# A change to a kernel

A Trainium2 kernel in raw Bass. Each change is traced through the code before it is run; then its result is given, and at the end why.

## The inputs

From the reference program:

~~~python
D_MODEL = 1024
BATCH = 1
SEQ = 512
DEPTH = 1
GRID_W = 64
CTX_LEN = 256
NA_HEADS = 8
NA_HEAD_DIM = 64
NA_WIDTH = NA_HEADS * NA_HEAD_DIM
NA_KH = 8
NA_KW = 16
NA_QB_W = 16
NA_KB_W = NA_QB_W + NA_KW
NA_NCB = GRID_W // NA_QB_W
HG_HEADS = 4
HG_DK = 128
HG_WIDTH = HG_HEADS * HG_DK
HG_CHUNK = 64
MIX_WIDTH = NA_WIDTH + HG_WIDTH
IN_COLS = 3 * NA_WIDTH + 5 * HG_WIDTH
PEER_HEADS = 8
PEER_NKEYS = 128
PEER_EXPERTS = PEER_NKEYS * PEER_NKEYS
PEER_TOPK = 16
PEER_DQ = 256
PEER_BLOCK = 128
N_MOD = 6
EPS = 1e-6
DEPTH_2 = 2
BLOCK = 128
RET_HEADS = 4
RET_DIM = 128
SB_HEADS = 8
SB_DIM = 64
DIFF_HEADS = 8
DIFF_DIM = 64
REL_BUCKETS = 32
REL_MAX_DIST = 128
D_FF = 2816
CONV_W = 3
ALPHA = (2 * DEPTH_2) ** 0.25
BETA = (8 * DEPTH_2) ** -0.25
LN_EPS = 1e-5
ROPE_BASE = 10000.0
RET_W = RET_HEADS * RET_DIM
SB_W = SB_HEADS * SB_DIM
EVEN_IN = 4 * RET_W + 3 * SB_W
EVEN_SPLITS = [RET_W, 2 * RET_W, 3 * RET_W, 4 * RET_W, 4 * RET_W + SB_W, 4 * RET_W + 2 * SB_W]
def setup_inputs(seed=0):
    out = dict(first_inputs(seed))
    for name, value in second_inputs(seed + 1).items():
        if name != "x":
            out[name + "_2"] = value
    return out
def setup_inputs(seed=0):
    import zlib
    import numpy as np
    out = dict(_drawn_inputs(seed))
    spreads = {}
    factors = {'b_mod': 4.555,
     'norm1': 4.495,
     'norm2': 13.128,
     'na_rpb': 8.0,
     'hg_lb': 4.556,
     'hg_norm': 5.717,
     'lam_q1_2': 8.0,
     'lam_k1_2': 8.0,
     'lam_q2_2': 42.44,
     'lam_k2_2': 33.528,
     'subln_g_2': 27.516,
     'conv_b_2': 6.339}
    for name, (base, spread) in spreads.items():
        noise = np.random.default_rng([zlib.crc32(name.encode()), seed]).standard_normal(out[name].shape)
        drawn = base * np.exp(spread * noise) if base else spread * noise
        out[name] = jnp.asarray(drawn.astype(out[name].dtype))
    for name, factor in factors.items():
        out[name] = (out[name] * factor).astype(out[name].dtype)
    return out
~~~

## The kernel

This version passes the check below. Parts that the changes do not touch are left out, as marked.

~~~python
# ... lines 1 to 4 stand in the diff
F32 = mybir.dt.float32
F32R = mybir.dt.float32r
U32 = mybir.dt.uint32
U8 = mybir.dt.uint8
ALU = mybir.AluOpType
ACT = mybir.ActivationFunctionType
AX = mybir.AxisListType
P = 128
D = 1024
KT = D // P
S = 512
C = 256
GRID_W, ROWS = 64, 8
NA_HEADS, NA_KH, NA_KW, QB, KB = 8, 8, 16, 16, 32
NCB = GRID_W // QB
KC0 = [min(max(QB * b - NA_KW // 2, 0), GRID_W - KB) for b in range(NCB)]
DR, DC = 2 * NA_KH - 1, 2 * NA_KW - 1
BIAS_W = KB + QB
HG_HEADS, HG_UNIT = 4, 128
PEER_HEADS, NKEYS, TOPK = 8, 128, 16
SLOTS = PEER_HEADS * TOPK
TT = S // P
RET_HEADS, SB_HEADS, DIFF_HEADS = 4, 8, 8
D_FF = 2816
FT = D_FF // P
DEPTH_2 = 2
ALPHA = (2 * DEPTH_2) ** 0.25
LAM_INIT = 0.8 - 0.6 * float(np.exp(-0.3 * 1))
EPS, LN_EPS = 1e-6, 1e-5
MASKED = -1e30
LN_EXP, SILU = "natural_log_exp_and_others", "silu_and_others"
BLK = 8
NSLOT = 4
NROW = 8
PARTS = [(0, 16 * a, 16 * b) for a, b in ((0, 1), (1, 2), (2, 4), (4, 8))] + [(j, 0, SLOTS) for j in range(1, TT)]
EXP_AT = [0, 4, 16, 36, 94, 184, 312]
EARLY, EARLY_IN_WQ, EARLY_FROM = 24, 20, 5
LAST = SLOTS * (TT - 1)
# ... lines 43 to 50 stand in the diff
            ("up0", 2 * FT), ("down0", FT),
            ("dq", 8), ("dk", 8), ("dv", 8), ("out_o", 8), ("up1", 2 * FT), ("down1", FT)]
FIRST, NCHUNK = {}, 0
# ... lines 54 to 71 stand in the diff
SPLIT_FROM, _n = {}, 0
for _name, _tiles in [("h1", KT), ("hc", KT), ("mix1", KT), ("h2", KT), ("x2", 2 * KT), ("mix2", KT), ("x3", KT), ("x4", KT),
                      ("mix3", KT), ("x5", KT)]:
    SPLIT_FROM[_name] = _n
    _n += _tiles
NORM_FROM = {name: KT * j for j, name in enumerate(("h1", "hc", "h2", "x3", "x4", "x5", "out"))}
PARAMS = [("norm1", KT), ("norm2", KT), ("norm_f", KT), ("b_mod", 48), ("hg_lb", 16), ("hg_norm", HG_HEADS),
          ("conv_w", 2 * 3 * 2 * FT), ("conv_b", 2 * 2 * FT), ("ln1_g", 2 * KT), ("ln1_b", 2 * KT),
          ("ln2_g", 2 * KT), ("ln2_b", 2 * KT), ("sub_g", 1), ("lam", 4), ("cc", 2 * KT),
          ("eps", 1), ("ln_eps", 1), ("one", 1), ("iota", TOPK), ("na_mask", NCB * KB)]
PCOL, NPAR = {}, 0
for _name, _n in PARAMS:
    PCOL[_name] = (NPAR, _n)
    NPAR += _n
def build(nc, t):
    ctx = ExitStack()
    place = {}
    with ctx:
        def sb(name, shape, dt=F32):
            x = ctx.enter_context(nc.sbuf_tensor(name, shape, dt))
            n = int(np.prod(shape[1:])) * (1 if dt == U8 else 4)
            place[name] = (nc.sbuf_base - n, list(shape))
            return x
        def over(name, dt, shape=None, column=0):
            offset, whole = place[name]
            return nc.alloc_sbuf_tensor_at(f"{name}_{'r' if dt == F32R else 'f'}{column}", shape or whole, dt,
                                           offset=offset + 4 * column)
        def sem(name):
            return ctx.enter_context(nc.semaphore(name))
        RING = sb("RING", [P, NSLOT, BLK * P])
        RHI = sb("RHI", [P, NSLOT, BLK * P], F32R)
        XL, XC = sb("XL", [P, KT, S]), sb("XC", [P, KT, C])
        HL, HC = sb("HL", [P, KT, S]), sb("HC", [P, KT, C])
        AR = sb("AR", [P, 30720])
        PAR = sb("PAR", [P, NPAR])
        IDN, ONES = sb("IDN", [P, P]), sb("ONES", [P, P])
        IDN_R = sb("IDN_R", [P, P], F32R)
        MOD = sb("MOD", [P, 48, 2])
        CS = sb("CS", [P, 2 * KT + 30])
        A1, A2 = sb("A1", [P, KT, 2]), sb("A2", [P, KT])
        STAT = sb("STAT", [P, S])
        SMALL = sb("SMALL", [P, 256])
        RLO, HL_R, HC_R, XC_R = (over(n, F32R) for n in ("RING", "HL", "HC", "XC"))
        RHI_F = over("RHI", F32)
        PS = ctx.enter_context(nc.psum_tensor("PS", [P, 8 * 512], F32))
        PEER_UV = nc.dram_tensor("peer_uv", (NKEYS * NKEYS, 2 * D), F32, kind="Internal").ap()
        def bank(b, a=0, n=512):
            return PS[:, b * 512 + a:b * 512 + a + n]
        def ar(a, n):
            return AR[:, a:a + n]
        def par(name):
            a, n = PCOL[name]
            return PAR[:, a:a + n]
        s_in = sem("inputs_landed")
        w_landed = [sem(f"chunk_landed{j}") for j in range(NSLOT)]
        chunk_used = sem("chunk_used")
        phase = sem("phase_done")
        dve_step, act_step, pool_step = sem("vector_step"), sem("scalar_step"), sem("gpsimd_step")
        w_high, w_split = sem("chunk_high_parts"), sem("chunk_split")
        x_split = sem("activations_split")
        norm_out = sem("norm_out")
        s_out = [sem(f"output_written{j}") for j in range(KT // 2)]
        def barrier(eng, n):
            eng.drain().then_inc(phase, 1)
            eng.wait_ge(phase, 4 * n)
        def passing(eng, n):
            eng.drain().then_inc(phase, 1)
        class Steps:
            def __init__(self, eng, s):
                self.eng, self.s, self.n = eng, s, 0
            def done(self, ins):
                ins.then_inc(self.s, 1)
                self.n += 1
            def wait(self):
                self.eng.wait_ge(self.s, self.n)
        def weights(pe, c):
            pe.wait_ge(w_landed[c % NSLOT], 16 * (c // NSLOT + 1))
        def part(ring, c, a, n):
            return ring[:, c % NSLOT, a:a + n]
        def three_passes(out, stationary, moving, pe, start, stop):
# ... lines 152 to 181 left out
        def rotary(eng, steps, src, dst, tmp):
# ... lines 183 to 186 left out
            for y, c1, c2, op in ((y1, cos, sin, ALU.subtract), (y2, sin, cos, ALU.add)):
                eng.tensor_tensor(ta, x1, c1, ALU.mult)
                steps.done(eng.tensor_tensor(tb, x2, c2, ALU.mult))
                steps.wait()
                steps.done(eng.tensor_tensor(y, ta, tb, op))
# ... lines 192 to 197 left out
        def grow(d, lv, cols):
            m, half = 1 << (lv - 1), (1 << lv) - 1
            q, k, f = (x[:, cols if x is not QE[d] else slice(0, 2048)].rearrange("p (n x) -> p n x", x=2 * m)
# ... lines 201 to 209 left out
        BT = EW.rearrange("p (h k m) -> p h k m", h=NA_HEADS, k=NA_KH)
# ... lines 211 to 219 left out
        NA_STEPS = NA_HEADS // 2 * NCB
# ... lines 221 to 224 left out
        LEVELS, NEAR_LEVELS = 8, 6
        SS = [x.rearrange("p (h n v) -> p h n v", h=HG_HEADS, n=TT) for x in (XCF, HCF)]
        EB = [SMALL[:, 128 + 24 * d:152 + 24 * d] for d in range(2)]
        HG_BLOCKS = (4, 5, 0, 1, 2, 3)
        LB, OML = SMALL[:, 176:184], SMALL[:, 184:192]
        HT = ar(0, 4096).rearrange("p (a b) -> p a b", a=TT)
        KEYS = ar(4096, 2048).rearrange("p (a b) -> p a b", a=16)
        Q2 = ar(6144, 2048).rearrange("p (a b) -> p a b", a=4)
        SCALL = ar(16384, 2048 * TT).rearrange("p (t a b) -> p t a b", t=TT, a=16)
        SC = [SCALL[:, j] for j in range(TT)]
        SC2 = ar(24576, 2048).rearrange("p (a b) -> p a b", a=16)
        V16 = ar(26624, 256).rearrange("p (a b) -> p a b", a=16)
        I16 = ar(26880, 256).bitcast(U32).rearrange("p (a b) -> p a b", a=16)
        I16F = ar(27136, 256)
        TOP = ar(27392, 128).rearrange("p (a b) -> p a b", a=8)
        POS, POSH, POSL = (ar(27520 + 128 * j, 128).bitcast(U32) for j in range(3))
        POSHF, POSLF, SEL1, SEL2, EXPV = (ar(27904 + 128 * j, 128) for j in range(5))
        SUMV = ar(28544, 8)
        IDX = XCF[:, 0:512].bitcast(U32)
        GATE, RAW, GA = XCF[:, 512:1024], XCF[:, 1024:1536], XCF[:, 1536:2048]
        ROWS_UV = [ar(4096 + 2 * D * j, 2 * D) for j in range(6)] + [
            RHI_F[:, 2 * j:2 * j + 2, :].rearrange("p a b -> p (a b)") for j in range(2)]
        SC2_FIRST = HCF[:, 0:1024].rearrange("p (a b) -> p a b", a=8)
        LATE_ROWS = [ar(16384 + 2 * D * j, 2 * D) for j in range(2)]
        WEIGHT = HCF[:, 1152:1664]
        EARLY_ROWS = [ar(28672, 2 * D), ar(24576, 2 * D), HLF[:, 0:2 * D], HLF[:, 2 * D:4 * D]]
        NEARLY = len(EARLY_ROWS)
        NSCALED = 6
        SCALED = [ar(28672 + D * j, D) for j in range(2)] + [HLF[:, D * j:D * j + D] for j in range(4)]
        four = lambda a: ar(a, 2048).rearrange("p (a b) -> p a b", a=4)
        RQ, RK, RG, SBQ, SBK, RV, SV, RQR, RKR = (four(2048 * j) for j in range(9))
        COS, SIN = ar(18432, 512), ar(18944, 512)
        DECAY = HLF[:, 2048:4096].rearrange("p (a b) -> p a b", a=4)
        PAST, NPAST, NTRI, NONE = (ar(19456 + 128 * j, 128) for j in range(4))
        SDEC = NP_
        RO = EW[:, 0:2048].rearrange("p (a b) -> p a b", a=4)
        RSQ = HLF[:, 0:2048].rearrange("p (a b) -> p a b", a=4)
        RST = HLF[:, 2048:4096].rearrange("p (a b) -> p a b", a=4)
        SBL, SBP = [HLF[:, 0:SBW], EW[:, 0:SBW]], [HLF[:, SBW:2 * SBW], EW[:, SBW:2 * SBW]]
        SBA = [HLF[:, 2 * SBW:3 * SBW], ar(14336, SBW), ar(14336 + SBW, SBW)]
        SBQ_TURNED, SBK_TURNED = (x.rearrange("p (a b) -> p a b", a=4) for x in (XCF, HCF))
        RT_BANKS = [(0, 1), (2, 7)]
        eight = lambda a: ar(a, 4096).rearrange("p (a b) -> p a b", a=8)
        DQL, DKL = over("AR", F32R, [P, KT, S], 0), over("AR", F32R, [P, KT, S], 4096)
        DK, STRIP = eight(4096), eight(12288)
        DQH = over("AR", F32R, [P, KT, S], 24576)
        DKH = [over("AR", F32R, [P, S], 28672 + S * h)[:] for h in range(4)] + [
            over("HL", F32R, [P, S], 3072 + S * h)[:] for h in range(2)] + [
            over("AR", F32R, [P, S], 16384 + S * h)[:] for h in (6, 7)]
        DLATE = 6
        MIX3S = parts_at(16384), parts_at(20480)
        DO = eight(20480)
        DV = ar(8192, 4096).rearrange("p (a b) -> p a b", a=TT)
        DP = [[x[:, a + 512 * r:a + 512 * r + 512] for r in range(2)] for x, a in ((HLF, 0), (HLF, 1024), (AR, 16384))]
        DWT = [HLF[:, 2048 + 512 * j:2560 + 512 * j] for j in range(2)]
        DNM, DRS, DRI = SMALL[:, 0:64], SMALL[:, 64:128], SMALL[:, 128:192]
        LAMS, NLAM, SUBG = SMALL[:, 192:198], SMALL[:, 198:199], SMALL[:, 199:200]
        DSS = DROOT = SMALL[:, 200:232]
        DJUNK = [STAT[:, P * j:P * j + P] for j in range(TT)]
        DBY_POOL = 7
        s_bt, s_hm, masks_ready = sem("bias_table_landed"), sem("level_masks_landed"), sem("level_masks_ready")
        s_keys, s_even, s_strip = sem("keys_landed"), sem("even_tables_landed"), sem("strips_landed")
        cs_ready, mod_ready = sem("silu_c_ready"), sem("modulation_ready")
        mod_rows, mod_turned = sem("modulation_rows"), sem("modulation_turned")
        par_in, cs_filled = sem("parameters_landed"), sem("silu_c_filled")
        ctx_sq, ctx_sum, ctx_root, ctx_scaled = sem("ctx_sq"), sem("ctx_sum"), sem("ctx_root"), sem("ctx_scaled")
        n1 = {"use": 0, **{k: sem(f"n1_{k}") for k in ("sq", "sum", "root", "scaled")}}
        rms_sems = {k: sem(f"rms_{k}") for k in ("res", "sq", "sum", "root", "scaled")}
        n2, nf = ({"use": j, **rms_sems} for j in range(2))
        ln_sems = {k: sem(f"ln_{k}") for k in ("res", "sq", "sum", "root", "scaled", "mean", "dev")}
        ln = [{"use": j, **ln_sems} for j in range(4)]
        seven_added = sem("seven_tiles_added")
        def after(eng, s, key, n, per):
            eng.wait_ge(s[key], s["use"] * per + n)
        v_turned, eye_ready = sem("v_turned"), sem("eye_ready")
        proj = [sem(f"proj{j}_evacuated") for j in range(3)]
        na = {k: sem(f"na_{k}") for k in ("bias", "s", "max", "exp", "p", "t", "pt", "av", "o", "inv")}
        lb_ready = sem("lower_bound_ready")
        hg = {k: sem(f"hg_{k}") for k in ("zero", "k", "q", "a", "grown", "near", "block", "context", "totals", "kt", "kz",
                                          "u", "state")}
# ... lines 305 to 311 stand in the diff
        row_scaled, scaled_used = sem("row_scaled"), sem("scaled_row_used")
        tile_added = sem("tile_added")
        strip_split = sem("strips_split")
        sb_turned = sem("stick_breaking_halves_turned")
        rt = {k: sem(f"rt_{k}") for k in ("s", "d", "av", "o", "sum", "dev", "sq", "var", "root")}
        sb_const = sem("sb_constants_ready")
        st = {k: sem(f"sb_{k}") for k in ("z", "l", "read", "sp", "w", "a", "o", "ev")}
        up_sems = {k: sem(f"up_{k}") for k in ("c", "half", "evac", "sg", "full", "high", "act", "down")}
        up = [{"use": l, **up_sems} for l in range(2)]
        df = {k: sem(f"df_{k}") for k in ("lam", "lams", "lame", "late", "s", "max", "exp", "w", "t", "wt", "av", "o",
# ... lines 322 to 330 stand in the diff
            return LATE_ROWS[n % NROW - 6] if n >= LAST and n % NROW >= 6 else ROWS_UV[n % NROW]
        def row_signal(n):
            return row_landed[n % NROW], 16 * (n // NROW + 1)
        def scaled_row(n):
            return row(n)[:, D:2 * D] if n < EARLY else SCALED[n % NSCALED]
        def sum_bank(tt, k):
            return bank(((4, 5), (3, 7))[tt % 2][k // 4], P * (k % 4), P)
        def norm_squares(g, k):
            n = (S - P, P)[g]
            return ar(n * k, n)
        nc_block = ctx.enter_context(nc.Block())
        @nc_block.sync
        def _(sp):
            sp.dma_start(PAR[:], t["par"]).then_inc(par_in, 16)
            sp.dma_start(XL[:], t["xl"]).then_inc(s_in, 16)
            sp.dma_start(XC[:], t["xc"]).then_inc(s_in, 16)
            sp.dma_start(IDN[:], t["ident"]).then_inc(s_in, 16)
            sp.dma_start(ONES[:], t["ones"]).then_inc(s_in, 16)
            for c in range(FIRST["rq"]):
# ... lines 350 to 357 stand in the diff
                    sp.dma_start(RING[:, j, :], t["wstream"][g * NSLOT + j]).then_inc(w_landed[j], 16)
            for j, s in enumerate(s_out):
                sp.wait_ge(norm_out, NORM_FROM["out"] + 2 * j + 2)
                sp.dma_start(t["out"][:, 2 * j:2 * j + 2], XL[:, 2 * j:2 * j + 2, :]).then_inc(s, 16)
            for s in s_out:
                sp.wait_ge(s, 16)
# ... lines 364 to 372 stand in the diff
                    if k >= 1:
                        ins = pool.tensor_tensor(STAT[:], STAT[:] if k >= 2 else x[:, 0, :], x[:, k, :], ALU.add)
# ... lines 375 to 383 stand in the diff
                pair, b = divmod(i // 2, NCB)
                h = 2 * pair + i % 2
# ... lines 386 to 395 stand in the diff
            pool.wait_ge(s_hm, 16)
            full = XCF.rearrange("p (d l x) -> p d l x", d=2, l=LEVELS)
            near = HM.rearrange("p (d l x) -> p d l x", d=2, l=NEAR_LEVELS)
            pool.wait_ge(na["bias"], 2 * NA_STEPS)
            for g in range(4):
                r = slice(32 * g, 32 * g + 32)
                pool.tensor_copy(near[r], full[r, :, 0:NEAR_LEVELS, r]).then_inc(masks_ready, 1)
# ... lines 403 to 408 stand in the diff
                pool.memset(AT[d], 0.0).then_inc(hg["zero"], 1)
# ... lines 410 to 415 stand in the diff
                    steps.wait()
                    ins = pool.tensor_tensor(total, total, by, ALU.mult)
                    if lv < LEVELS - 1:
# ... lines 419 to 436 stand in the diff
                    n = SLOTS * tt + j
                    if n == 2:
                        pool.wait_ge(ht_full, 2 * TT)
                    if n == EARLY:
                        pool.wait_ge(chunk_used, FIRST["wq"] + 16)
                        pool.wait_ge(pk_s, 16)
                    if NEARLY <= n < EARLY:
                        pool.wait_ge(scaled_used, n - NEARLY + 1)
                    if EARLY <= n < EARLY + NROW:
                        pool.wait_ge(dotted, n - NROW + 1)
                    if n >= EARLY + NROW:
                        pool.wait_ge(row_scaled, n - NROW + 1)
                    pool.indirect_dma_start(row(n), None, PEER_UV,
                                            bass.IndirectOffsetOnAxis(ap=IDX[:, n:n + 1], axis=0)
                                            ).then_inc(row_signal(n)[0], 16)
            pool.wait_ge(scaled_used, SLOTS * TT)
            for dst, name in ((COS, "cos"), (SIN, "sin"), (HLF[:, 2048:4096], "decay"), (ar(19456, 512), "sb_masks")):
                pool.dma_start(dst, t[name]).then_inc(s_even, 16)
            pool.wait_ge(proj[1], 8)
            pool.wait_ge(s_even, 64)
            rotary(pool, steps, RK, RKR, HCF)
            barrier(pool, 8)
            for src, turned in ((SBQ, SBQ_TURNED), (SBK, SBK_TURNED)):
                for r, to in zip(HALVES, HALVES[::-1]):
                    pool.dma_start(turned[to], src[r]).then_inc(sb_turned, 16)
            barrier(pool, 9)
            barrier(pool, 10)
            add_seven(ln[0], "res", XL)
            barrier(pool, 11)
            add_seven(ln[1], "res", XL)
            barrier(pool, 12)
            pool.dma_start(STRIP, t["strips"]).then_inc(s_strip, 16)
            barrier(pool, 13)
            for h in range(DBY_POOL):
                pool.wait_ge(df["root"], h + 1)
                for ib in range(TT):
                    o = DO[:, h, P * ib:P * ib + P]
                    ins = pool.tensor_scalar(o, o, DROOT[:, TT * h + ib:TT * h + ib + 1], None, ALU.mult)
                ins.then_inc(df["scaled"], 1)
            add_seven(ln[2], "res", XL)
            barrier(pool, 14)
            add_seven(ln[3], "res", XL)
        @nc_block.tensor
        def _(pe):
            def split(name, k):
                pe.wait_ge(x_split, SPLIT_FROM[name] + k + 1)
            def parts(c, k):
                return part(RHI, c, P * k, P), part(RLO, c, P * k, P)
            def tile(xs, k, cols=slice(None)):
                return [x[:, k, cols] for x in xs]
            def tiles(c, n, xs, name, to, free, base=0, xs2=None, to2=None, follow=None, lead=None, lag=2, led=False):
                together = 3 if base == 0 else 0
                if together and not led:
                    pe.wait_ge(w_split, nth_split(c + together - 1) + 1)
                for k in range(KT if together and not led else 0):
                    if lead is not None:
                        lead(k)
                    split(name, k)
                    for i in range(together):
                        mm = three_passes(to(i), parts(c + i, k), tile(xs, k), pe, k == 0, k == KT - 1)
                        if k == KT - 1:
                            mm.then_inc(chunk_used, 1)
                if together and follow is not None:
                    for i in range(together - lag):
                        follow(i)
                for i in range(together, n):
                    pe.wait_ge(w_split, nth_split(c + i) + 1)
                    b = base + i
                    if b >= 3:
                        if isinstance(free, dict):
                            after(pe, free, "res", b - 2, KT)
                        else:
                            pe.wait_ge(free, b - 2)
                    for k in range(KT):
                        mm = three_passes(to(b), parts(c + i, k), tile(xs, k), pe, k == 0, k == KT - 1)
                    if xs2 is not None:
                        for k in range(KT):
                            mm = three_passes(to2(b), parts(c + i, k), tile(xs2, k), pe, k == 0, k == KT - 1)
                    mm.then_inc(chunk_used, 1)
                    if follow is not None and i >= 2:
                        follow(i - lag)
                if follow is not None:
# ... lines 519 to 521 left out
            def token_tiles(c, stationary, first, free, base):
                if free is not None:
                    pe.wait_ge(free, base)
                for j in range(4):
                    pe.wait_ge(w_split, nth_split(c + j) + 1)
                    for i, (xs, cols) in enumerate(stationary):
# ... lines 528 to 531 left out
                    mm.then_inc(chunk_used, 1)
# ... lines 533 to 535 left out
            def total(b, src, ready, n=S, piece=None):
                for k in range(KT):
                    if piece is not None:
                        pe.wait_ge(ready, piece * (k + 1))
                    mm = pe.matmul(bank(b, 0, n), ONES[:], src[:, k, :], start=(k == 0), stop=(k == KT - 1))
                return mm
            def add_up(b, x, k, s, ready, total):
                after(pe, s, ready, k + 1, KT)
# ... lines 544 to 546 left out
            def with_seven(n, x, s, ready, total):
                def last(k):
# ... lines 549 to 552 left out
                    after(pe, s, ready, KT, KT)
                    pe.matmul(bank(6), ONES[:], x[:, k, :], start=False, stop=True).then_inc(s[total], 1)
                return last
            def rms(s):
                return with_seven(1, SQUARES, s, "sq", "sum")
            def mean(s):
                return with_seven(2 + s["use"], XL, s, "res", "mean")
            def variance(s):
                for k in range(KT):
                    add_up(7, SQUARES, k, s, "sq", "sum")
            def modulation(c, which, b):
# ... lines 564 to 569 left out
                mm.then_inc(chunk_used, len(which))
# ... lines 571 to 577 left out
            def keep_clock(b, n):
                for _ in range(n):
# ... lines 580 to 582 left out
            for i in range(0, 16, 2):
                modulation(FIRST["mod1"], (i, i + 1), 7)
                if i == 2:
                    pe.wait_ge(s_in, 64)
                    pe.wait_ge(n1["sq"], 1)
# ... lines 588 to 592 left out
            passing(pe, 1)
# ... lines 594 to 618 left out
            def na_scores(t):
                pair, b = divmod(t, NCB)
# ... lines 621 to 623 left out
                for x, r in enumerate(HALVES):
                    pe.matmul(bank(2 * (t % 2) + x, 256, 256), QT[r, pair, P * b:P * b + P], KC[r, pair, :],
                              start=True, stop=True)
                for x, r in enumerate(HALVES):
# ... lines 628 to 640 left out
            def na_values(t):
                pair, b = divmod(t, NCB)
# ... lines 643 to 645 left out
                for j, w in enumerate((2 * b, 2 * b + 1, 8, 9)):
                    for x, r in enumerate(HALVES):
# ... lines 648 to 660 left out
            made = iter(range(32))
            def modulate(n):
                for _ in range(n // 2):
                    i = next(made)
                    modulation(FIRST["mod2"], (i, next(made)), 6 + i // 16)
            def level(lv, d):
                pe.wait_ge(hg["k"], d + 1)
                if lv >= 1:
                    pe.wait_ge(hg["q"], d + 1)
                if lv >= 2:
                    pe.wait_ge(hg["grown"], 2 * (lv - 2) + d + 1)
                if 2 <= lv < LEVELS - 1:
                    pe.wait_ge(hg["near"], 2 * (lv - 2) + d + 1)
                if lv == LEVELS - 1 and d == 1:
                    pe.wait_ge(hg["block"], 5)
                q = QE[d] if lv else HQ
                if lv < NEAR_LEVELS:
                    blocks = [(32 * g, 32 * g, 32) for g in range(4)]
                else:
                    m = 1 << (lv - 1)
                    blocks = [(a, a + m, m) if d == 0 else (a + m, a, m) for a in range(0, P, 2 * m)]
                for u in range(16):
                    for a, b, m in blocks:
                        if lv < LEVELS - 1:
                            to = bank(2 * d + lv % 2, 32 * u, 32)
# ... lines 686 to 691 left out
            for lv in range(LEVELS):
                for d in range(2):
                    level(lv, d)
                    if lv < LEVELS - 2:
                        modulate(2)
            for d in range(2):
# ... lines 698 to 701 left out
                for n, b in enumerate(HG_BLOCKS):
# ... lines 703 to 718 left out
            passing(pe, 4)
# ... lines 720 to 730 left out
            for h in range(HG_HEADS):
                pe.wait_ge(ho["sq"], h + 1)
# ... lines 733 to 738 left out
            tiles(FIRST["out"], KT, MIXS, "mix1", main, n2, follow=rms(n2))
            passing(pe, 7)
# ... lines 741 to 775 left out
            def norm_sum(g):
                for k in range(KT):
                    after(pe, nf, "sq", KT * g + k + 1, KT)
# ... lines 779 to 781 left out
            def lead_rq(g, k):
                split("x2", KT * g + k)
                for i in range(3):
                    mm = three_passes(bank(i)[:, NORM_COLS[g]], parts(FIRST["rq"] + i, k), tile(X2S, k, NORM_COLS[g]), pe,
                                      k == 0, k == KT - 1)
                    if g == 1 and k == KT - 1:
                        mm.then_inc(chunk_used, 1)
            tiles(FIRST["wq"], 16, H2S, "h2", main, wq_evac, follow=key_scores, lag=1)
            for n in range(EARLY_IN_WQ, SLOTS * TT):
# ... lines 791 to 795 left out
                if n == LEAD_AT:
                    pe.wait_ge(w_split, nth_split(FIRST["rq"] + 2) + 1)
# ... lines 798 to 806 left out
            for name in ("rq", "rk", "rg", "sq", "sk"):
                b = tiles(FIRST[name], 4, X2S, "x2", main, free, b, led=name == "rq")
# ... lines 809 to 812 left out
            def rt_scores(t):
# ... lines 814 to 816 left out
                for x in range(2):
                    a = 2 * pair + x
                    for y, r in enumerate(HALVES):
# ... lines 820 to 842 left out
            for h in range(RET_HEADS):
                pe.wait_ge(rt["sq"], h + 1)
# ... lines 845 to 866 left out
            def sb_weights(h):
                pe.wait_ge(sb_const, 1)
                pe.wait_ge(st["sp"], h + 1)
# ... lines 870 to 887 left out
            def sb_values(p):
# ... lines 889 to 891 left out
                for n, (j, at, a, w) in enumerate(((0, 0, 0, 128), (0, 128, 512, 384), (1, 128, 128, 128),
                                                   (1, 256, 896, 256), (2, 256, 256, 128), (2, 384, 1152, 128),
                                                   (3, 384, 384, 128))):
                    for y, r in enumerate(HALVES):
# ... lines 896 to 913 left out
            passing(pe, 11)
            keep_clock(5, 15)
            def ffn(l):
                u, c0 = up[l], FIRST[f"up{l}"]
                pe.wait_ge(w_split, nth_split(c0 + 2) + 1)
                pe.wait_ge(u["evac"], 2 * FT * l + 3)
                for k in range(KT):
                    split(("x3", "x5")[l], k)
                    for j in range(3):
                        mm = three_passes(bank(j), parts(c0 + j, k), tile(XFS, k), pe, k == 0, k == KT - 1)
                        if k == KT - 1:
                            mm.then_inc(chunk_used, 1)
# ... lines 926 to 932 left out
                for k in range(KT):
                    if k >= 3:
                        after(pe, ln[2 * l + 1], "res", k - 2, KT)
                    for f in range(FT):
                        n = FT * k + f
                        if n % BLK == 0:
                            pe.wait_ge(w_split, nth_split(c + n // BLK) + 1)
                        mm = three_passes(bank(k % 3), parts(c + n // BLK, n % BLK), tile(FACTS, f), pe, f == 0,
                                          f == FT - 1)
                        if n % BLK == BLK - 1:
                            mm.then_inc(chunk_used, 1)
# ... lines 944 to 950 left out
            def weights_up(pe, u, c0, g, j):
                pe.wait_ge(w_split, g * BLK + (nth_split(c0 + j) + 1))
# ... lines 953 to 955 left out
                mm.then_inc(chunk_used, 1)
            ffn(0)
            passing(pe, 12)
# ... lines 959 to 972 left out
            def df_scores(i):
# ... lines 974 to 977 left out
                if ib == 0 and h >= DLATE:
                    pe.wait_ge(df["late"], h - DLATE + 1)
                q, k = slice(P * ib, P * ib + P), slice(0, n)
                to = [bank(2 * (i % 2) + x, 0, n) for x in range(2)]
                for x in range(2):
                    for m, y in enumerate(STRIPS):
# ... lines 984 to 1034 left out
            passing(pe, 14)
# ... lines 1036 to 1038 left out
        def _(act):
            steps = Steps(act, act_step)
            def chunk(c):
                act.wait_ge(chunk_used, c + 1)
# ... lines 1043 to 1046 left out
            def rms(s, gain, shift, to):
                act.preload_act_table_set(LN_EXP)
                for k in range(KT):
                    after(act, s, "res", k + 1, KT)
                    act.activation(ar(S * k, S), XL[:, k, :], ACT.Square).then_inc(s["sq"], 1)
                after(act, s, "sum", 1, 1)
                root(STAT[:], bank(6), 1.0 / D, "eps").then_inc(s["root"], 1)
# ... lines 1054 to 1058 left out
            def layer_norm(s, g, b):
                act.preload_act_table_set(LN_EXP)
                for k in range(KT):
                    after(act, s, "dev", k + 1, KT)
                    act.activation(ar(S * k, S), HL[:, k, :], ACT.Square).then_inc(s["sq"], 1)
                after(act, s, "sum", 1, 1)
                root(STAT[:], bank(7), 1.0 / D, "ln_eps").then_inc(s["root"], 1)
# ... lines 1066 to 1072 left out
            act.activation(SQ[:, 0:4096], XL[:].rearrange("p k s -> p (k s)"), ACT.Square).then_inc(n1["sq"], 1)
# ... lines 1074 to 1076 left out
            root(STAT[:], bank(0), 1.0 / D, "eps").then_inc(n1["root"], 1)
            act.wait_ge(ctx_sum, 1)
            root(SMALL[:], bank(1, 0, C), 1.0 / D, "eps").then_inc(ctx_root, 1)
# ... lines 1080 to 1091 left out
            for i in range(4):
                chunk(FIRST["q"] + i)
                done(act.activation(QT[:, i, :].rearrange("p (b r c) -> p r b c", b=NCB, r=ROWS),
                                    bank(b % 3).rearrange("p (r b c) -> p r b c", r=ROWS, b=NCB), ACT.Copy,
# ... lines 1096 to 1102 left out
            for i in range(4):
                chunk(FIRST["v"] + i)
                for w in range(NCB):
# ... lines 1106 to 1119 left out
            for d, name in enumerate(("zf", "zb")):
# ... lines 1121 to 1176 left out
            for d in range(2):
                act.wait_ge(hg["totals"], d + 1)
                for n, b in enumerate(HG_BLOCKS):
                    act.wait_ge(hg["kt"], 6 * d + n + 1)
                    act.activation(Z[d][:, 512 * b:512 * b + 512], bank(2 * d + n % 2), ACT.Copy).then_inc(hg["kz"], 1)
            passing(act, 4)
            barrier(act, 5)
            for h in range(HG_HEADS):
                act.wait_ge(ho["o"], h + 1)
                act.activation(HLF[:, 512 * h:512 * h + 512], bank(h), ACT.Copy)
                act.activation(HLF[:, 2048 + 512 * h:2560 + 512 * h], bank(h), ACT.Square).then_inc(ho["sq"], 1)
# ... lines 1188 to 1190 left out
            evacuate_rows(1, FIRST["mod2"], 6)
            evacuate_rows(2, FIRST["mod2"] + 16, 7)
            barrier(act, 6)
            rms(n2, lambda k: A2[:, k:k + 1], lambda k: MOD[:, 24 + k, 0:1], HL)
# ... lines 1195 to 1207 left out
            def scale_pair(n):
                if n in EXP_AT[1:]:
                    top_exp(EXP_AT.index(n))
                for i, (tt, lo, hi) in enumerate(PARTS):
# ... lines 1212 to 1219 left out
                for x in range(2):
# ... lines 1221 to 1223 left out
                    elif n >= EARLY:
                        act.wait_ge(scaled_used, n + x - NSCALED + 1)
                    act.activation(scaled_row(n + x), row(n + x)[:, D:2 * D], ACT.Copy,
                                   scale=WEIGHT[:, n + x:n + x + 1]).then_inc(row_scaled, 1)
            for i in range(16):
                chunk(FIRST["wq"] + i)
# ... lines 1230 to 1240 left out
            def norm_square(g):
                for k in range(KT):
                    after(act, nf, "res", KT * g + k + 1, KT)
                    act.activation(norm_squares(g, k), XL[:, k, NORM_COLS[g]], ACT.Square).then_inc(nf["sq"], 1)
            def norm_root(g):
                after(act, nf, "sum", g + 1, 1)
                root(STAT[:, NORM_COLS[g]], bank(6)[:, NORM_COLS[g]], 1.0 / D, "eps").then_inc(nf["root"], 1)
# ... lines 1248 to 1258 left out
            for name, dst, func, by in (("rq", RQ, ACT.Copy, 1.0), ("rk", RK, ACT.Copy, 1.0), ("rg", RG, ACT.Silu, 1.0),
                                        ("sq", SBQ, ACT.Copy, 0.125), ("sk", SBK, ACT.Copy, 1.0)):
# ... lines 1261 to 1273 left out
            for h in range(RET_HEADS):
                act.wait_ge(rt["dev"], h + 1)
                act.activation(RSQ[:, h, :], RO[:, h, :], ACT.Square).then_inc(rt["sq"], 1)
# ... lines 1277 to 1306 left out
            def ffn(l):
                u, cw, cb = up[l], PCOL["conv_w"][0] + 3 * 2 * FT * l, PCOL["conv_b"][0] + 2 * FT * l
                c0 = FIRST[f"up{l}"]
                def pair(g, j):
                    for x in (2 * j, 2 * j + 1):
                        act.wait_ge(chunk_used, g * BLK + (c0 + x + 1))
# ... lines 1313 to 1373 left out
        def _(dve):
            steps = Steps(dve, dve_step)
            def split_chunk(c, g=0, per=0):
                hi, lo, x = (r[:, c % NSLOT, :] for r in (RHI, RLO, RING))
                n = nth_split(c)
# ... lines 1379 to 1381 left out
                dve.tensor_tensor(lo, x, hi.bitcast(F32), ALU.subtract).then_inc(w_split, 1)
# ... lines 1383 to 1399 left out
            def finish(s, src, name, x, parts):
                after(dve, s, "root", 1, 1)
                for k in range(KT + 2):
                    if k < KT:
                        dve.tensor_tensor(HL[:, k, :], src[:, k, :], STAT[:], ALU.mult).then_inc(s["scaled"], 1)
                    if k >= 2 and name is not None:
# ... lines 1406 to 1408 left out
            def layer_norm(s, early, name, x, parts):
                after(dve, s, "mean", 1, 1)
                for k in range(KT):
                    dve.scalar_tensor_tensor(HL[:, k, :], bank(6), -1.0 / D, XL[:, k, :], ALU.mult,
# ... lines 1413 to 1457 left out
            for t in range(NA_STEPS + 3):
# ... lines 1459 to 1471 left out
                if t >= 3:
                    pair, b = divmod(t - 3, NCB)
# ... lines 1474 to 1482 left out
            def grow_state(d, lv):
                qs, q_by, ks, k_by, total, by = grow(d, lv, slice(0, 2048))
                dve.wait_ge(hg["a"], 2 * lv + d + 1)
# ... lines 1486 to 1488 left out
                if lv < NEAR_LEVELS:
                    take(d, lv)
                dve.wait_ge(hg["grown"], 2 * (lv - 1) + d + 1)
                steps.done(dve.tensor_tensor(total, total, by, ALU.mult))
            def take(d, lv):
                if lv >= 1:
                    dve.wait_ge(hg["near"], 2 * (lv - 1) + d + 1)
                mask = near[:, d, lv].unsqueeze(1).to_broadcast([P, 16, 32])
                to, src = (x.rearrange("p (u t) -> p u t", u=16) for x in (NEAR[d], bank(2 * d + lv % 2)))
# ... lines 1498 to 1503 left out
            for lv in range(LEVELS):
                for d in range(2):
                    if lv == 0:
                        dve.wait_ge(hg["zero"], d + 1)
                        dve.wait_ge(hg["a"], d + 1)
                        take(d, lv)
                    else:
                        grow_state(d, lv)
                    if lv == LEVELS - 1:
# ... lines 1513 to 1527 left out
            passing(dve, 4)
# ... lines 1529 to 1544 left out
            for k in range(KT):
                if k + ahead < KT:
                    split_chunk(FIRST["out"] + k + ahead)
                dve.wait_ge(chunk_used, FIRST["out"] + k + 1)
                dve.scalar_tensor_tensor(XL[:, k, :], bank(k % 3), MOD[:, 16 + k, 0:1], XL[:, k, :], ALU.mult,
                                         ALU.add).then_inc(n2["res"], 1)
            first_chunks("wq")
            normed(n2, "h2", HL, H2S)
            barrier(dve, 7)
            dots_made = [0]
            def dots(k):
                for n in range(dots_made[0], dots_made[0] + k):
                    dve.wait_ge(*row_signal(n))
                    u = row(n)[:, 0:D]
# ... lines 1559 to 1585 left out
            def best_pairs(i, between):
# ... lines 1587 to 1635 left out
                for x, e in enumerate((eq, eq2)):
# ... lines 1637 to 1645 left out
                dve.scalar_tensor_tensor(IDX[:, one], SEL1[:, cols], float(NKEYS), SEL2[:, cols], ALU.mult,
# ... lines 1647 to 1661 left out
            split_chunk(FIRST["wq"] + ahead)
            first_keys(0, range(2), nothing)
            split_chunk(FIRST["wq"] + ahead + 1)
            best_pairs(0, nothing)
            for c in range(ahead + 2, 16):
# ... lines 1667 to 1669 left out
                split_chunk(FIRST["wq"] + c)
# ... lines 1671 to 1715 left out
            for c in range(ahead):
                split_chunk(FIRST["rq"] + c)
# ... lines 1718 to 1723 left out
            chunks("rq", ahead)
# ... lines 1725 to 1729 left out
            for name in ("sq", "sk", "rv", "sv"):
# ... lines 1731 to 1757 left out
            for h in range(SB_HEADS):
# ... lines 1759 to 1768 left out
                split_tile(x, SBS[h % 2][0][:], SBS[h % 2][1][:], st["sp"])
# ... lines 1770 to 1774 left out
            def residual(s, c, n_chunks, split, tile_end, ready, *norm):
                for k in range(KT):
# ... lines 1777 to 1779 left out
                    ready(k)
# ... lines 1781 to 1783 left out
            def mix_out(name, s, *norm):
                c = FIRST[name]
                residual(s, c, KT, ahead, lambda k: k, lambda k: dve.wait_ge(chunk_used, c + k + 1), *norm)
            def ffn(l, *norm):
# ... lines 1788 to 1811 left out
                def ready(k):
                    last = FT * k + FT - 1
                    if last % BLK == BLK - 1:
                        dve.wait_ge(chunk_used, FIRST[f"down{l}"] + last // BLK + 1)
# ... lines 1816 to 1818 left out
                residual(ln[2 * l + 1], FIRST[f"down{l}"], FT, ahead, lambda k: (FT * k + FT - 1) // BLK, ready, *norm)
# ... lines 1820 to 1826 left out
            for c in range(16):
                split_chunk(FIRST["dq"] + c + ahead)
                dve.wait_ge(chunk_used, FIRST["dq"] + c + 1)
# ... lines 1830 to 1849 left out
            for i in range(n_df + 5):
# ... lines 1851 to 1874 left out
                if i % TT == 0 and 1 <= i // TT <= DIFF_HEADS - DLATE:
                    h = DLATE + i // TT - 1
                    split_tile(DK[:, h, :], DKH[h], DKL[:, h, :], df["late"])
# ... lines 1878 to 1904 left out
def constants():
# ... lines 1906 to 1909 left out
    for d in range(2):
        masks[:, d, 0] = np.eye(P)
        for lv in range(1, 8):
            m = 1 << (lv - 1)
            late = i // m % 2 == 1
            s_half, t_half = (~late, late) if d == 0 else (late, ~late)
            masks[:, d, lv] = (i[:, None] // (2 * m) == i[None, :] // (2 * m)) & s_half[:, None] & t_half[None, :]
    t["level_masks"] = masks.reshape(P, -1)
    na = np.zeros((ROWS, QB, NCB, KB), f)
    for b in range(NCB):
# ... lines 1920 to 1941 left out
def layout(a):
# ... lines 1943 to 1945 left out
    pairs = lambda w: w.reshape(D, 2, 2, 2, 64).transpose(0, 1, 3, 2, 4).reshape(D, 512)
    gated = lambda w: w.reshape(-1, 2, FT, P).swapaxes(1, 2).reshape(-1, 2 * D_FF)
    w_mod = a["w_mod"][0]
    stream = {"mod1": feature_chunks(w_mod[:, :2 * D]), "mod2": feature_chunks(w_mod[:, 2 * D:5 * D]),
              "mod3": feature_chunks(w_mod[:, 5 * D:]),
# ... lines 1951 to 1953 left out
              "out": feature_chunks(a["w_out"][0]), "wq": feature_chunks(a["peer_wq"][0]),
              "rq": feature_chunks(pairs(part(we, 0))), "rk": feature_chunks(pairs(part(we, 1))),
              "rv": token_chunks(part(we, 2)), "rg": feature_chunks(part(we, 3)),
              "sq": feature_chunks(part(we, 4)), "sk": feature_chunks(part(we, 5)), "sv": token_chunks(part(we, 6)),
              "out_e": feature_chunks(a["w_out_even_2"][0]),
              "dq": feature_chunks(wo[:, :D]), "dk": feature_chunks(wo[:, D:2 * D]),
              "dv": np.concatenate([token_chunks(wo[:, 2 * D + 512 * x:2 * D + 512 * x + 512]) for x in range(2)]),
# ... lines 1961 to 1966 left out
    for j, name in enumerate(("lam_q1_2", "lam_k1_2", "lam_q2_2", "lam_k2_2")):
# ... lines 1968 to 1981 left out
    return {"wstream": np.concatenate([stream[n] for n, _ in SECTIONS]),
            "par": np.concatenate([params[n] for n, _ in PARAMS], 1),
            "xl": tokens(a["x"][0]), "xc": tokens(a["ctx"][0]),
            "na_bias": bias, "keys": a["peer_keys"][0].reshape(16, NKEYS, P).transpose(2, 0, 1),
            "peer_u": a["peer_u"][0], "peer_v": a["peer_v"][0],
# ... lines 1987 to 1989 left out
def kernel(**inputs):
    import concourse.bacc as bacc
    from concourse.bass_utils import run_bass_kernel_spmd
# ... lines 1993 to 2000 left out
    return r.results[0]["out_x"].transpose(2, 1, 0).reshape(1, S, D)
~~~

## The check

Each version is built for the chip and then run in the instruction-level simulator with its race detector on. The run must end, and the outputs must be finite and agree with the reference within bounds. A version can fail by a data race, a semaphore race, a deadlock, NaN or inf, wrong values, a read of memory that it has not written, or a refusal by the build. The simulator fills memory that was never written with NaN and refuses most reads of bytes that still belong to an earlier tile.

## Change 1, to the kernel above

~~~diff
--- before.py
+++ after.py
@@ -1,4 +1,5 @@
 from contextlib import ExitStack
+from itertools import islice
 import concourse.bass as bass
 import numpy as np
 from concourse import mybir
@@ -43,8 +44,7 @@
 NORM_COLS = (slice(0, LAST // SLOTS * P), slice(LAST // SLOTS * P, S))
 ADD_AT, SQUARE_AT, SUM_AT, ROOT_AT, SCALE_AT, LEAD_AT = (LAST + a for a in (24, 40, 56, 64, 72, 96))
 COPY_ROWS = 256
-COPIES = 2 * NKEYS * NKEYS // COPY_ROWS
-POOL_COPIES = NA_HEADS // 2 * NCB + 12
+COPIES, IN_FLIGHT = 2 * NKEYS * NKEYS // COPY_ROWS, 3
 SECTIONS = [("mod1", 16), ("q", 4), ("k", 4), ("v", 4), ("hq", 4), ("zf", 4), ("zb", 4), ("i", 4), ("g", 4),
             ("mod2", 24), ("mod3", 8), ("out", 8), ("wq", 16),
             ("rq", 4), ("rk", 4), ("rg", 4), ("sq", 4), ("sk", 4), ("rv", 4), ("sv", 4), ("out_e", 8),
@@ -54,18 +54,6 @@
 for _name, _n in SECTIONS:
     FIRST[_name] = NCHUNK
     NCHUNK += _n
-COPIES_AFTER, _n = {}, 0
-for _c in range(FIRST["q"], FIRST["rq"]):
-    if _c < FIRST["q"] + 3:
-        _more = 0
-    elif _c < FIRST["mod2"]:
-        _more = 2 if _c % 2 == 0 or _c % 3 == 0 else 1
-    else:
-        _more = 2 if _c % 4 == 0 and _c < FIRST["out"] else int(_c < FIRST["wq"])
-        _more = 4 if _c == FIRST["wq"] + 3 else _more
-    COPIES_AFTER[_c] = range(_n, _n + _more)
-    _n += _more
-assert _n + POOL_COPIES == COPIES
 WHOLE = [(FIRST[_name], dict(SECTIONS)[_name]) for _name in ("mod1", "mod2", "mod3")]
 def nth_split(c):
     return c - sum(n for first, n in WHOLE if first < c)
@@ -305,7 +293,7 @@
         ho = {k: sem(f"ho_{k}") for k in ("o", "sq", "sum", "root")}
         wq_evac, ht_full, ht_evac = sem("wq_evacuated"), sem("ht_full"), sem("ht_evacuated")
         pk_s, pk_sc, pk_top, pk_exp, pk_idx = (sem(f"pk_{k}") for k in ("s", "sc", "top", "exp", "idx"))
-        uv_copied, uv_copied_late = sem("peer_uv_copied"), sem("peer_uv_copied_late")
+        uv_copied = [sem(f"peer_uv_copied{j}") for j in range(IN_FLIGHT)]
         row_landed = [sem(f"row_landed{j}") for j in range(NROW)]
         dotted = sem("rows_dotted")
         gelu, weight_ready, gate_ready = sem("gelu"), sem("weight_ready"), sem("gate_ready")
@@ -322,9 +310,9 @@
                                           "squares", "root", "scaled", "scaled_last", "turned")}
         dv_evac = sem("dv_evacuated")
         SQUARES = ar(0, 4096).rearrange("p (k s) -> p k s", k=KT)
-        def copy_rows(eng, i, done):
+        def copy_rows(pool, i):
             rows, x = slice(COPY_ROWS * (i // 2), COPY_ROWS * (i // 2 + 1)), i % 2
-            eng.dma_start(PEER_UV[rows, D * x:D * x + D], t[("peer_u", "peer_v")[x]][rows]).then_inc(done, 16)
+            pool.dma_start(PEER_UV[rows, D * x:D * x + D], t[("peer_u", "peer_v")[x]][rows]).then_inc(uv_copied[i % IN_FLIGHT], 16)
         def row(n):
             if n < EARLY:
                 return EARLY_ROWS[n % NEARLY]
@@ -350,8 +338,6 @@
                 if c >= NSLOT:
                     sp.wait_ge(chunk_used, c - NSLOT + 1)
                 sp.dma_start(RING[:, c % NSLOT, :], t["wstream"][c]).then_inc(w_landed[c % NSLOT], 16)
-                for i in COPIES_AFTER.get(c, ()):
-                    copy_rows(sp, i, uv_copied)
             with sp.Fori(FIRST["rq"] // NSLOT, NCHUNK // NSLOT) as g:
                 for j in range(NSLOT):
                     sp.wait_ge(chunk_used, g * NSLOT + (j - NSLOT + 1))
@@ -364,9 +350,15 @@
         @nc_block.gpsimd
         def _(pool):
             steps = Steps(pool, pool_step)
-            late = iter(range(COPIES - POOL_COPIES, COPIES))
-            def add_seven(s, ready, x):
+            to_copy = iter(range(COPIES))
+            def copies(n, paced=False):
+                for i in islice(to_copy, n):
+                    if paced:
+                        pool.wait_ge(uv_copied[i % IN_FLIGHT], 16 * (i // IN_FLIGHT))
+                    copy_rows(pool, i)
+            def add_seven(s, ready, x, behind=0):
                 for k in range(KT - 1):
+                    copies(behind)
                     after(pool, s, ready, k + 1, KT)
                     if k >= 2:
                         steps.wait()
@@ -375,9 +367,13 @@
                         if k < KT - 2:
                             steps.done(ins)
                 ins.then_inc(seven_added, 1)
+            pool.wait_ge(chunk_used, 10)
+            copies(3)
             barrier(pool, 1)
             pool.dma_start(BT, t["na_bias"]).then_inc(s_bt, 16)
-            barrier(pool, 2)
+            passing(pool, 2)
+            copies(52, paced=True)
+            pool.wait_ge(phase, 4 * 2)
             pool.dma_start(XCF, t["level_masks"]).then_inc(s_hm, 16)
             pool.wait_ge(s_bt, 16)
             for i in range(2 * NA_STEPS):
@@ -386,10 +382,8 @@
                 off = QB * b - KC0[b]
                 if i >= 4:
                     pool.wait_ge(na["s"], i - 3)
-                if i % 2 == 0:
-                    copy_rows(pool, next(late), uv_copied_late)
-                if i % 8 == 3:
-                    copy_rows(pool, next(late), uv_copied_late)
+                if i % 4 != 3:
+                    copies(1)
                 pool.tensor_tensor(NBM[i % 4].rearrange("p (k j) -> p k j", k=NA_KH), BT[:, h, :, QB - off:QB - off + KB],
                                    par("na_mask")[:, KB * b:KB * b + KB].unsqueeze(1).to_broadcast([P, NA_KH, KB]),
                                    ALU.add).then_inc(na["bias"], 1)
@@ -403,6 +397,7 @@
                 pool.wait_ge(masks_ready, g + 1)
             pool.memset(MROWS[2], 0.0).then_inc(phase, 1)
             pool.wait_ge(phase, 4 * 3)
+            copies(2)
             for d in range(2):
                 pool.memset(NEAR[d], 0.0).then_inc(hg["zero"], 1)
             for d in range(2):
@@ -410,6 +405,8 @@
             for d in range(2):
                 pool.wait_ge(hg["k"], d + 1)
                 for lv in range(1, LEVELS):
+                    if lv % 3 == 0:
+                        copies(1)
                     steps.wait()
                     _, _, ks, k_by, total, by = grow(d, lv, slice(2048, 3072))
                     steps.done(pool.tensor_tensor(ks, ks, k_by, ALU.mult))
@@ -419,18 +416,19 @@
                         steps.done(ins)
                 ins.then_inc(hg["context"], 1)
             passing(pool, 4)
-            barrier(pool, 5)
-            for _ in range(4):
-                copy_rows(pool, next(late), uv_copied_late)
-            barrier(pool, 6)
+            passing(pool, 5)
+            copies(14, paced=True)
+            pool.wait_ge(phase, 4 * 5)
+            passing(pool, 6)
+            copies(6, paced=True)
+            pool.wait_ge(phase, 4 * 6)
             pool.dma_start(KEYS, t["keys"]).then_inc(s_keys, 16)
-            add_seven(n2, "sq", SQUARES)
+            copies(2)
+            add_seven(n2, "sq", SQUARES, behind=1)
             passing(pool, 7)
-            pool.wait_ge(w_split, nth_split(FIRST["wq"] + 2) + 1)
-            for i in late:
-                copy_rows(pool, i, uv_copied_late)
-            pool.wait_ge(uv_copied, 16 * (COPIES - POOL_COPIES))
-            pool.wait_ge(uv_copied_late, 16 * POOL_COPIES)
+            copies(COPIES, paced=True)
+            for j, s in enumerate(uv_copied):
+                pool.wait_ge(s, 16 * len(range(j, COPIES, IN_FLIGHT)))
             for i, (tt, lo, hi) in enumerate(PARTS):
                 pool.wait_ge(pk_idx, i + 1)
                 for j in range(lo, hi):
~~~

### Trace

**Step 1. The hunks in order.**
- Import: `islice` is added.
- Constants: `POOL_COPIES` goes and `IN_FLIGHT = 3` comes in. `COPIES` keeps its formula.
- The `COPIES_AFTER` table and its assert are removed.
- Semaphores: `uv_copied` and `uv_copied_late` become a list of three.
- `copy_rows(pool, i)` increments `uv_copied[i % 3]`. It writes DRAM `PEER_UV`.
- SP: its copies are removed. The ring loads stay.
- Pool: `to_copy`, `copies` and `behind` in `add_seven` are new, as is a `chunk_used` wait of 10 before barrier 1.
- Pool: barriers 2, 5 and 6 are each split into `passing`, copies and a `phase` wait.
- Pool: copies are placed in the bias loop, after phase 3, in the level loop and around `add_seven(n2)`.
- Pool: the `w_split` wait on `FIRST["wq"] + 2` is removed. The final waits become a loop over three semaphores.

**Step 2. Are all rows copied exactly once?** `COPIES` = 2*16384/256 = 128. The calls take 3, 52, then 24 in the bias loop (32 trips, those with i % 4 == 3 skipped), then 2. The level loop gives lv 3 and 6 for two d, so 4. Then come 14, 6, 2, and seven in `add_seven(n2, ..., behind=1)` (KT - 1 trips). That makes 114, and `copies(COPIES, paced=True)` takes the last 14. `islice` over one shared iterator consumes exactly n items and stops quietly at the end. Later `add_seven` calls use `copies(0)`, which issues nothing. Copy i covers rows 256*(i//2) onward and half i % 2, so the destinations are disjoint: i=0 is rows 0..255 of u, i=127 is rows 16128..16383 of v. No row is missed or doubled.

**Step 3. Can a paced wait be met by the wrong increments?** The Trainium skill (DMA: Bandwidth & Descriptors) warns that with two DMAs in flight on one semaphore, an intermediate count can be reached by parts of both. The wait before copy i is `uv_copied[i % 3] >= 16 * (i // 3)`.
- i=3: semaphore 0 has had only copy 0, total 16, wait 16.
- i=54, last of the 52: semaphore 0 has had copies 0, 3, ..., 51, which is 18, total 288, wait 288.
- i=85, first paced one after the unpaced copies 55..84: semaphore 1 has had 1, 4, ..., 82, which is 28, total 448, wait 448.

Each wait demands every increment issued so far on that semaphore. Several unpaced copies share a semaphore, but no wait asks for a partial sum. The next increment is issued only after the wait. The hazard in the warning therefore needs a count that this code never waits for.

**Step 4. Final waits.** `len(range(j, 128, 3))` is 43, 43, 42, which sums to 128. The values are 688, 688, 672, the full totals. The indirect reads of `PEER_UV` follow on the same engine, so every copied byte has landed before the first gather.

**Step 5. Does the new wait at 10 deadlock?** PE runs `for i in range(0, 16, 2)` with `modulation`, which ends in `mm.then_inc(chunk_used, len(which))`, so 2 per trip. Ten is reached after the trip i=8, before `passing(pe, 1)`. At i=2 PE waits for `s_in` 64 (four SP loads) and `n1["sq"]`, produced by ACT's first Square. Formerly Pool did nothing before barrier 1, so no producer in that stretch can depend on Pool work. SP reloads on `chunk_used, c - NSLOT + 1` and needs no Pool signal. Lines 588 to 592 are left out, but a dependence there on Pool passing barrier 1 would have needed phase 4, which includes PE's own later arrival in the ordinary count. No cycle shows. Only PE is seen incrementing `chunk_used`, and its count only rises.

**Step 6. Phase arithmetic.** `barrier` is a drain with an increment and then a wait; `passing` is the first half. At phase 2 Pool increments, copies, then waits 8, and `XCF` is still loaded only after that wait. At 4 and 5 Pool previously did `passing(4)` and then the increment of `barrier(5)` with no wait between, and it does the same now. Increment 6 still follows the wait for 20, and `KEYS` is loaded after the wait for 24. Each increment keeps its place relative to Pool's phase waits, so no other engine's threshold can be met by an increment that moved ahead. Copies between the halves touch only DRAM.

**Step 7. Can the paced copies stall somebody for ever?** Pool's increments for 2, 5 and 6 precede the copies, and a DMA completion needs no engine. The bias adds and `hg["zero"]` come later in time but still come.

**Step 8. Step semaphore and `ins`.** In `add_seven`, `copies(behind)` sits before `after(...)`, and `steps.wait()` still precedes the dependent add at k >= 2. `copies` neither uses `steps` nor rebinds `ins`, so `seven_added` rides on the last add. In the level loop the copy comes before `steps.wait()`, so the chain on `ks` and `total` keeps its wait.

**Step 9. The removed waits.** Did the wait on `w_split` for `wq + 2`, or the one on SP's copies, order anything else? After them come gathers into `ar(28672)`, `ar(24576)` and HL. Each is behind `pool.wait_ge(pk_idx, i + 1)`. DVE runs `first_chunks("wq")`, `barrier(dve, 7)`, then `split_chunk(FIRST["wq"] + ahead)`, `first_keys` and `best_pairs(0)`, so the first indices follow barrier 7 and the early wq splits. SP's last copy had followed only its wait for `chunk_used` at `FIRST["wq"]`, while DVE had waited for all eight "out" chunks before that barrier. For n == 2 `ht_full` remains, and for n == EARLY the waits on `chunk_used` and `pk_s` remain. The exact line incrementing `pk_idx` is left out, but it can only follow the writes to `IDX`. These orderings subsume the lost ones.

**Step 10. Build.** Pool's `late` and the names `uv_copied_late`, `POOL_COPIES` and `COPIES_AFTER` have no printed use left. A plain fp32 DRAM-to-DRAM DMA from Pool was already issued in this kernel and casts nothing. One semaphore is added; the printed names come to 156 of the 256 on the core, of which some are reserved. SBUF and PSUM do not change. The longest unpaced run is 30 copies, 55..84, spread over the bias and level loops. Rows are 4 KiB runs, so one copy needs only hundreds of descriptors. The Trainium skill names a 16 KiB per partition carveout but gives no capacity in outstanding copies, so a small doubt stays.

**Step 11. Weighing.** No fault was found. The riskiest new access is the gather from `PEER_UV`, now fed wholly by Pool copies on three shared semaphores. `pool.wait_ge(s, 16 * len(range(j, COPIES, IN_FLIGHT)))` closes it with full totals. The forecast is that the version will pass, with left-out waits and the software ring as residual risk.

Verdict before the run: it passes the check (chance of passing: 90 in 100).

### Result

The version passed the check. It also gave the right result on a Trainium2 chip.

## Why change 1 passed

A near version failed with a semaphore race:

~~~text
SemaphoreRace: Pool (I-374) waits for semaphore $192 peer_uv_copied >= 64, which can be met by Pool (I-368) (incremented it to 64) and also by Pool (I-372) (incremented it to 96): on hardware the wait may pass after either.
~~~

From that version to this one (the hunks that bear on the fault; one other is left out):

~~~diff
--- before.py
+++ after.py
@@ -45,5 +45,5 @@
 ADD_AT, SQUARE_AT, SUM_AT, ROOT_AT, SCALE_AT, LEAD_AT = (LAST + a for a in (24, 40, 56, 64, 72, 96))
 COPY_ROWS = 256
-COPIES = 2 * NKEYS * NKEYS // COPY_ROWS
+COPIES, IN_FLIGHT = 2 * NKEYS * NKEYS // COPY_ROWS, 3
 SECTIONS = [("mod1", 16), ("q", 4), ("k", 4), ("v", 4), ("hq", 4), ("zf", 4), ("zb", 4), ("i", 4), ("g", 4),
             ("mod2", 24), ("mod3", 8), ("out", 8), ("wq", 16),
@@ -294,5 +294,5 @@
         wq_evac, ht_full, ht_evac = sem("wq_evacuated"), sem("ht_full"), sem("ht_evacuated")
         pk_s, pk_sc, pk_top, pk_exp, pk_idx = (sem(f"pk_{k}") for k in ("s", "sc", "top", "exp", "idx"))
-        uv_copied = sem("peer_uv_copied")
+        uv_copied = [sem(f"peer_uv_copied{j}") for j in range(IN_FLIGHT)]
         row_landed = [sem(f"row_landed{j}") for j in range(NROW)]
         dotted = sem("rows_dotted")
@@ -313,5 +313,5 @@
         def copy_rows(pool, i):
             rows, x = slice(COPY_ROWS * (i // 2), COPY_ROWS * (i // 2 + 1)), i % 2
-            pool.dma_start(PEER_UV[rows, D * x:D * x + D], t[("peer_u", "peer_v")[x]][rows]).then_inc(uv_copied, 16)
+            pool.dma_start(PEER_UV[rows, D * x:D * x + D], t[("peer_u", "peer_v")[x]][rows]).then_inc(uv_copied[i % IN_FLIGHT], 16)
         def row(n):
             if n < EARLY:
@@ -352,8 +352,8 @@
             steps = Steps(pool, pool_step)
             to_copy = iter(range(COPIES))
-            def copies(n, in_flight=None):
+            def copies(n, paced=False):
                 for i in islice(to_copy, n):
-                    if in_flight is not None and i >= in_flight:
-                        pool.wait_ge(uv_copied, 16 * (i - in_flight + 1))
+                    if paced:
+                        pool.wait_ge(uv_copied[i % IN_FLIGHT], 16 * (i // IN_FLIGHT))
                     copy_rows(pool, i)
             def add_seven(s, ready, x, behind=0):
@@ -373,5 +373,5 @@
             pool.dma_start(BT, t["na_bias"]).then_inc(s_bt, 16)
             passing(pool, 2)
-            copies(52, in_flight=3)
+            copies(52, paced=True)
             pool.wait_ge(phase, 4 * 2)
             pool.dma_start(XCF, t["level_masks"]).then_inc(s_hm, 16)
@@ -427,6 +427,7 @@
             add_seven(n2, "sq", SQUARES, behind=1)
             passing(pool, 7)
-            copies(COPIES, in_flight=3)
-            pool.wait_ge(uv_copied, 16 * COPIES)
+            copies(COPIES, paced=True)
+            for j, s in enumerate(uv_copied):
+                pool.wait_ge(s, 16 * len(range(j, COPIES, IN_FLIGHT)))
             for i, (tt, lo, hi) in enumerate(PARTS):
                 pool.wait_ge(pk_idx, i + 1)
~~~

The easiest place to break is the pacing of copies that share a semaphore. Here `copy_rows` increments `uv_copied[i % IN_FLIGHT]`, and before copy i Pool runs `pool.wait_ge(uv_copied[i % IN_FLIGHT], 16 * (i // IN_FLIGHT))`. Exactly i // 3 copies have been issued on that semaphore by then, so only their full total meets the wait: 32 at i = 6, from copies 0 and 3. The unpaced copies 55 to 84 keep this true, because i alone chooses both semaphore and count.

The near version put every copy on one `uv_copied` and waited for `16 * (i - in_flight + 1)`. A wait for 64 belongs to i = 6, when copies 0 to 5 had been issued, 96 in all. The message says that 64 can be met by I-368 (to 64) or I-372 (to 96); these are likely copies 3 and 5. No wait orders their increments, so the wait does not say which copy ended.

The deciding rule is the message's. The Trainium skill's DMA page agrees: two DMAs in flight on one semaphore can fill each other's count, so each in-flight slot needs its own. In the near version those waits only paced the copies, and the final `16 * COPIES` was a full total; harm to its data on a chip is not run.

The trace in hindsight. The forecast was right. Step 3 decided it: it showed that each paced wait asks for everything issued on its semaphore, with 16 at i = 3, 288 at i = 54 and 448 at i = 85, and these recount. So do the 128 copies of step 2 and the 688, 688 and 672 of step 4.

Step 9 rested on the left-out line that increments `pk_idx`, and step 5 partly on left-out PE lines. The pass in the simulator and the right result on the chip settle the doubt of step 10 about 30 unpaced copies on the software ring, for this kernel as run.

To carry over. When a change paces DMAs with several in flight, check that each wait asks for the full total issued so far on its semaphore, or that every issued increment it does not count is ordered after those it counts; rotating one semaphore per in-flight slot, with index and count both taken from the copy number, gives the full total.
